# A change to a kernel

A Trainium2 kernel in raw Bass. Each change is traced through the code before it is run; then its result is given, and at the end why.

## The inputs

From the reference program:

~~~python
D_MODEL = 1024
BATCH = 1
SEQ = 256
DEPTH = 2
HEAD_DIM = 64
D_MIX = D_MODEL
GROUP_W = D_MIX // 4
N_HEADS_A = GROUP_W // HEAD_DIM
N_HEADS_B = GROUP_W // HEAD_DIM
N_GROUPS_C = 4
N_GROUPS_D = 4
MOBA_BLOCK = 256
MOBA_TOPK = 3
QBLOCK = 128
ROPE_THETA = 500000.0
ROPE_DIM = HEAD_DIM // 4
SGU_CHUNK = 128
POOL_WINDOWS = (2, 4, 8, 16)
D_FF = 2816
CONV_WIDTH = 3
DN_ALPHA = (2 * DEPTH) ** 0.25
DN_BETA = (8 * DEPTH) ** -0.25
LN_EPS = 1e-5
IN_SIZES = (GROUP_W, GROUP_W, GROUP_W, GROUP_W, GROUP_W, GROUP_W, N_HEADS_B, GROUP_W, GROUP_W, GROUP_W)
IN_SPLITS = tuple(int(s) for s in np.cumsum(IN_SIZES)[:-1])
N_IN = int(sum(IN_SIZES))
CHUNK = 64
DN_HEADS = 8
DN_DK = 128
DN_DV = 128
DN_WIDTH = DN_HEADS * DN_DK
CONV_K = 4
SA_HEADS = 8
SA_HD = 128
SA_WIDTH = SA_HEADS * SA_HD
IDX_HEADS = 8
IDX_HD = 64
TOPK_MAX = 256
Q_BLOCK = 128
XA_HEADS = 4
XA_HD = 256
XA_WIDTH = XA_HEADS * XA_HD
N_MEM = 256
ROPE_DIV = 4
D_FF_2 = ((8 * D_MODEL // 3 + 255) // 256) * 256
def setup_inputs(seed=0):
    out = dict(first_inputs(seed))
    for name, value in second_inputs(seed + 1).items():
        if name != "x":
            out[name + "_2"] = value
    return out
def setup_inputs(seed=0):
    import zlib
    import numpy as np
    out = dict(_drawn_inputs(seed))
    spreads = {}
    factors = {'b_forget': 33.104,
     'sgu_ln_g': 3.576,
     'sgu_ln_b': 5.495,
     'norm_mem_2': 8.0,
     'dn_norm_2': 14.483,
     'norm_final_2': 8.074,
     'norm_ffn_2': 5.857}
    for name, (base, spread) in spreads.items():
        noise = np.random.default_rng([zlib.crc32(name.encode()), seed]).standard_normal(out[name].shape)
        drawn = base * np.exp(spread * noise) if base else spread * noise
        out[name] = __import__('jax').numpy.asarray(drawn.astype(out[name].dtype))
    for name, factor in factors.items():
        out[name] = (out[name] * factor).astype(out[name].dtype)
    return out
~~~

## The kernel

This version passes the check below. Parts that the changes do not touch are left out, as marked.

~~~python
from contextlib import ExitStack
import numpy as np
import concourse.bass as bass
from concourse import mybir
F32 = mybir.dt.float32
F32R = mybir.dt.float32r
I32 = mybir.dt.int32
ALU = mybir.AluOpType
ACT = mybir.ActivationFunctionType
AX_X = mybir.AxisListType.X
P = 128
T = 256
# ... lines 13 to 15 left out
DEPTH = 2
# ... lines 17 to 35 left out
    at, out = 0, {}
# ... lines 37 to 65 left out
    at = t[None, None, None, :]
# ... lines 67 to 102 left out
    def step(self, ins):
        self.n += 1
        ins.then_inc(self.sem, 1)
        self.eng.wait_ge(self.sem, self.n)
# ... lines 107 to 174 left out
    def up(self, name, *key, by=1):
        sem = self.handle(name)
        assert (name, *key) not in self.value, (name, key)
        self.count[BOTH_BLOCKS.get(name, name)] += by
        self.value[(name, *key)] = self.count[BOTH_BLOCKS.get(name, name)]
        return sem, by
    def at(self, name, *key):
        sem = self.handle(name)
        return sem, (self.known[(name, *key)] if self.known else 1)
class Area:
    def __init__(self, nc, start, end):
        self.nc, self.at, self.end = nc, start, end
# ... lines 187 to 207 left out
class Stream:
    def __init__(self, sig, raw, hi, lo, units):
        self.sig, self.raw, self.hi, self.lo, self.units = sig, raw, hi, lo, units
        self.sources, self.halves, self.ends, self.begun, self.hooks = [], [], {}, {}, {}
# ... lines 212 to 227 left out
    def send(self, sp, upto):
        sig = self.sig
        for n in range(self.sent, min(upto, len(self.sources))):
            source, count, last = self.sources[n]
            if n >= RAWS:
                sp.wait_ge(*sig.at("low", self.sources[n - RAWS][2]))
            sp.dma_start(self.raw[:, n % RAWS, 0:count * HW], source).then_inc(*sig.up(f"loaded{n % RAWS}", n, by=16))
            self.sent = n + 1
# ... lines 236 to 238 left out
        sig = self.sig
# ... lines 240 to 248 left out
        sig = self.sig
# ... lines 250 to 253 left out
    def act(self, act, pos):
        for q in range(self.at_act, pos // 2 + 1):
            for h in (range(HALVES) if q == 0 else (q + HALVES - 1,)):
                self.high(act, h)
            if q in self.ends and self.ends[q].act is not None:
                self.ends[q].act(act)
        self.at_act = max(self.at_act, pos // 2 + 1)
# ... lines 261 to 269 left out
    def dve(self, dve, pos):
        for q in range(self.at_dve, pos // 2 + 1):
            if q in self.ends and self.ends[q].dve is not None:
                self.ends[q].dve(dve)
            if ("dve", q) in self.hooks:
                self.hooks["dve", q](dve)
        self.at_dve = max(self.at_dve, pos // 2 + 1)
    def pe(self, pe, pos):
        sig = self.sig
# ... lines 279 to 316 left out
class Mixer1:
    def __init__(self, net, l):
        self.net, self.l = net, l
# ... lines 320 to 323 left out
        sig = net.sig
        def copied(name, dst, bank, unit):
            def act(act):
                act.wait_ge(*sig.at("product", unit().last))
                act.activation(dst, bank[:, :].rearrange("p (i t) -> p i t", i=2), ACT.Copy).then_inc(*sig.up("in_out", l, name))
# ... lines 329 to 349 left out
        def fm(name, bank, act, need=(), halves=2):
# ... lines 351 to 362 left out
        for n, (k, after) in enumerate(((4, "sgu"), (6, "pool"), (0, "A"), (2, "B"))):
# ... lines 364 to 371 left out
        self.units = [u[n] for n in ("gate", "cvdp", "cu", "aq", "ak", "bq", "bk", "abv", "o0", "o1", "o2", "o3")]
        self.groups = [("A", 0, self.aqk, 0, 0), ("A", 1, self.aqk, 0, 0), ("B", 0, self.bqk, 2, 256), ("B", 1, self.bqk, 2, 256)]
    def at(self, half):
        return 2 * (self.u["gate"].first + half)
    def pe(self, pe):
        net, l, sig = self.net, self.l, self.net.sig
        K, main, m = net.K, net.main, net.mem1
# ... lines 379 to 383 left out
        def scores(g):
            name, qt, qk, y0, v0 = self.groups[g]
            nk, q0 = (qt + 1) * P, qt * P
# ... lines 387 to 492 left out
    def act(self, act):
        net, l, sig = self.net, self.l, self.net.sig
        main, m = net.main, net.mem1
        def exponentials(g):
            name, qt, qk, y0, v0 = self.groups[g]
            nk = (qt + 1) * P
# ... lines 499 to 504 left out
        def turned_copy(g):
            name, qt, qk, y0, v0 = self.groups[g]
            n = 4 * (qt + 1)
            act.wait_ge(*sig.at("turned", l, g))
            act.activation(m["pt"][g][:, :, :], net.t1[g][:, 0:n * P].rearrange("p (n q) -> p n q", n=n), ACT.Copy
                           ).then_inc(*sig.up("turned_copy", l, g))
# ... lines 511 to 523 left out
        act.activation(lf[:, 2, :], lf[:, 1, :], ACT.Exp, scale=-1.0).then_inc(*sig.up("forget_exp", l))
# ... lines 525 to 530 left out
        act.wait_ge(*sig.at("banded", l))
# ... lines 532 to 537 left out
        for i in range(2):
            act.activation(net.ys[0][:, 6 + i, :], net.pool_bank[:, i * 256:(i + 1) * 256], ACT.Copy,
                           scale=net.prm(l, "pool_scale")[:, i:i + 1]).then_inc(*sig.up("y_high", l, "pool", i))
        main.act(act, self.at(13))
        high("sgu", 0, net.ys[0][:, 4:6, :], m["sgu"][:, :, :], ("sgu_done", l))
        main.act(act, self.at(14))
        exponentials(0)
# ... lines 545 to 553 stand in the diff
        main.act(act, self.at(20))
        weighted_high(0)
        turned_copy(2)
# ... lines 557 to 565 left out
        net, l, sig = self.net, self.l, self.net.sig
        main, m = net.main, net.mem1
# ... lines 568 to 573 left out
    def dve(self, dve):
        net, l, sig = self.net, self.l, self.net.sig
        K, main, m, prm = net.K, net.main, net.mem1, net.prm
        step = net.dve_chain.step
        lf = m["lf"]
        y, ab, lg = lf[:, 0, :], lf[:, 1, :], lf[:, 2, :]
        def weigh(g):
            name, qt, qk, y0, v0 = self.groups[g]
            nk = (qt + 1) * P
            sm = m["sm"][g][:, :, 0:nk]
            v = net.s1[g][:, 0:4 * nk].rearrange("p (h k) -> p h k", h=4)
            if name == "B":
                mask = m["forget"][:, qt, :, 0:nk]
            else:
                mask = K("causal").rearrange("p (q k) -> p q k", q=2)[:, qt:qt + 1, 0:nk].to_broadcast([P, 4, nk])
# ... lines 589 to 591 left out
            dve.tensor_tensor(sm, v, mask, ALU.add).then_inc(*sig.up("masked", l, g))
# ... lines 593 to 595 left out
        def normalise(g):
            name, qt, qk, y0, v0 = self.groups[g]
            nk = (qt + 1) * P
            sm = m["sm"][g][:, :, 0:nk]
            dve.wait_ge(*sig.at("exped", l, g))
            step(dve.reciprocal(m["rc"][:, g, :], m["sum"][:, g, :]))
            dve.tensor_tensor(sm, sm, m["rc"][:, g, :].unsqueeze(2).to_broadcast([P, 4, nk]), ALU.mult
                              ).then_inc(*sig.up("normed", l, g))
# ... lines 604 to 648 left out
        for i in range(2):
            dve.scalar_tensor_tensor(net.ys[1][:, 6 + i, :], net.pool_bank[:, i * 256:(i + 1) * 256],
                                     prm(l, "pool_scale")[:, i:i + 1], net.ys[0][:, 6 + i, :].bitcast(F32),
                                     ALU.mult, ALU.subtract).then_inc(*sig.up("y_low", l, "pool", 1 - i))
# ... lines 653 to 664 left out
        for i in range(2):
            dve.tensor_tensor(net.ys[1][:, 4 + i, :], m["sgu"][:, i, :], net.ys[0][:, 4 + i, :].bitcast(F32), ALU.subtract
# ... lines 667 to 676 stand in the diff
            c = slice(qt * P, (qt + 1) * P)
            dve.wait_ge(*sig.at("y_high", l, name, qt))
            dve.tensor_tensor(net.ys[1][:, y0:y0 + 2, c], net.o1[g % 2][:, 0:256].rearrange("p (i q) -> p i q", i=2),
                              net.ys[0][:, y0:y0 + 2, c].bitcast(F32), ALU.subtract).then_inc(*sig.up("y_low", l, name, qt))
        main.dve(dve, self.at(27))
class Feed1:
    def __init__(self, net, l):
        self.net, self.l = net, l
        sig, chunk, m = net.sig, net.chunk1, net.mem1
# ... lines 686 to 688 left out
        self.units = []
        ready = net.norm_ready("ln1", l)
        def conv_unit(n, i, val):
# ... lines 692 to 694 left out
            view = bank[:, :].rearrange("p (i t) -> p i t", i=2)
# ... lines 696 to 711 left out
            def act(act):
                act.wait_ge(*sig.at("product", u.last))
                if n >= 3:
                    act.wait_ge(*(sig.at("hid", l, (n - 3) // 2) if (n - 3) % 2 else sig.at("silu", l, (n - 3) // 2)))
                for j in range(2):
                    ins = act.activation(cb[:, j, :], view[:, j, :], ACT.Identity, scale=taps[:, 2, c0 + j:c0 + j + 1],
                                         bias=bias[:, c0 + j:c0 + j + 1])
                ins.then_inc(*sig.up("affine", l, n))
                if n:
                    late(act, n - 1)
                if n == 21:
                    late(act, n)
# ... lines 724 to 745 left out
            def dve(dve):
                dve.wait_ge(*sig.at("hid_high", l, i))
                dve.tensor_tensor(net.hs1[1][:, 2 * (i % 3):2 * (i % 3) + 2, :], m["hid"][:, i % 2, :, :],
                                   net.hs1[0][:, 2 * (i % 3):2 * (i % 3) + 2, :].bitcast(F32), ALU.subtract
                                   ).then_inc(*sig.up("hid_low", l, i))
# ... lines 751 to 766 left out
        net, l = self.net, self.l
# ... lines 768 to 772 left out
    def end(self):
# ... lines 774 to 783 stand in the diff
    def __init__(self, net, key, l, y, after, last):
        self.net, self.key, self.l, self.y, self.after, self.last = net, key, l, y, after, last
        self.tb = [net.bank[i] for i in range(4)]
        self.more = ("o" if key == "ln1" else "down", l)
    def end(self):
        return 2 * (self.after().last + 1)
    def pe(self, pe):
        net, sig, k_l = self.net, self.net.sig, (self.key, self.l)
# ... lines 792 to 803 left out
        net, sig, k_l = self.net, self.net.sig, (self.key, self.l)
# ... lines 805 to 818 left out
    def dve(self, dve):
        net, sig, k_l = self.net, self.net.sig, (self.key, self.l)
        step = net.dve_chain.step
        net.main.dve(dve, self.end())
        for tt in range(TT):
            for half in range(2):
                c = slice(half * HALF, (half + 1) * HALF)
                if tt == TT - 1 and half == 1:
                    dve.wait_ge(*sig.at("product", self.after().last))
                else:
                    dve.wait_ge(*sig.at("summed", self.more, tt, half))
# ... lines 830 to 836 left out
        for tt in range(TT):
# ... lines 838 to 840 left out
            for half in range(2):
# ... lines 842 to 852 left out
                ins.then_inc(*sig.up("x_final", 2 * tt + half))
        if self.last:
            dve.wait_ge(*sig.at("x_final", 3))
# ... lines 856 to 866 left out
    def pool(self, pool):
        net, sig, k_l = self.net, self.net.sig, (self.key, self.l)
# ... lines 869 to 873 left out
        for tt in range(TT):
            for half in range(2):
                c = slice(half * HALF, (half + 1) * HALF)
                net.main.pool(pool, self.end() + 2 * (4 if self.key == "ln1" else 2) * (2 * tt + half))
                pool.wait_ge(*sig.at("xn", *k_l, tt, half))
                net.pool_chain.step(pool.tensor_tensor(net.xtok[:, tt, c], net.xn[:, tt, c], rows[:, 0, c], ALU.mult))
                pool.tensor_tensor(net.xtok[:, tt, c], net.xtok[:, tt, c], rows[:, 1, c], ALU.add
# ... lines 881 to 886 stand in the diff
            sp.dma_start(net.ln_rows[self.key][:, :, :], net.ln_dram(1, self.key)).then_inc(
                *sig.up("ln_rows_" + self.key, 1, by=16))
# ... lines 889 to 899 left out
class Norm2:
    def __init__(self, net, key, l, after=None, more=None):
        self.net, self.key, self.l, self.after, self.more = net, key, l, after, more
        self.tb = [net.bank[i] for i in range(4)]
        self.gain = net.prm2(l, key)
    def end(self):
        return 2 * (self.after().last + 1)
    def pe(self, pe):
        net, sig, k_l = self.net, self.net.sig, (self.key, self.l)
# ... lines 909 to 918 left out
    def act(self, act):
        net, sig, k_l = self.net, self.net.sig, (self.key, self.l)
# ... lines 921 to 927 left out
        for i in range(4):
            act.wait_ge(*sig.at("turned_x", *k_l, i))
            for j in range(2):
                k = 2 * i + j
                ins = act.activation(net.xs[0][:, k, :], self.tb[i][:, j * T:(j + 1) * T], ACT.Copy,
                                     scale=self.gain[:, k:k + 1])
            ins.then_inc(*sig.up("x_turned_high", *k_l, i))
    def dve(self, dve):
        net, sig, k_l = self.net, self.net.sig, (self.key, self.l)
        step = net.dve_chain.step
        if self.after is not None:
            net.main.dve(dve, self.end())
        for tt in range(TT):
            for half in range(2):
                c = slice(half * HALF, (half + 1) * HALF)
                if self.after is not None:
                    if tt == TT - 1 and half == 1:
                        dve.wait_ge(*sig.at("product", self.after().last))
# ... lines 946 to 971 left out
    def sp(self, sp):
        return
class Final:
    def __init__(self, net, after, more):
        self.net, self.after, self.more = net, after, more
    def end(self):
        return 2 * (self.after().last + 1)
# ... lines 979 to 981 left out
        net, sig, main = self.net, self.net.sig, self.net.main
# ... lines 983 to 996 left out
        net, sig = self.net, self.net.sig
        step = net.dve_chain.step
# ... lines 999 to 1022 left out
    def sp(self, sp):
        net, sig = self.net, self.net.sig
        net.main.send(sp, len(net.main.sources))
        sp.wait_ge(*sig.at("turned_x", "norm_ffn", DEPTH - 1, 3))
        sp.dma_start(net.mem2["gain"][:, :], net.a["norm_final"].to_broadcast([P, D])).then_inc(*sig.up("gain_loaded", by=16))
        for tt in range(TT):
            for half in range(2):
                c = slice(half * HALF, (half + 1) * HALF)
                sp.wait_ge(*sig.at("finished", tt, half))
                sp.dma_start(net.out[tt * P:(tt + 1) * P, c], net.xn2[:, tt, c]).then_inc(*sig.up("stored", tt, half, by=16))
        sp.wait_ge(*sig.at("stored", 1, 1))
class Feed2:
    def __init__(self, net, l):
        self.net, self.l = net, l
        sig, chunk, m = net.sig, net.chunk2, net.mem2
        ready = net.norm_ready("norm_ffn", l)
        self.units, self.down = [], []
# ... lines 1040 to 1052 left out
            def act(act):
                act.wait_ge(*sig.at("product", u.last))
                if i >= 2:
                    act.wait_ge(*sig.at("hid", "second", l, i - 2))
                act.activation(m["gates"][:, i % 2, :, :], bank[:, :].rearrange("p (i t) -> p i t", i=2), ACT.Silu
                               ).then_inc(*sig.up("silu", "second", l, i))
                if i:
                    high(act, i - 1)
            def dve(dve):
                if i:
                    low(dve, i - 1)
# ... lines 1064 to 1068 left out
            def act(act):
                if i == 10:
                    high(act, i)
            def dve(dve):
                dve.wait_ge(*sig.at("product", u.last))
                dve.wait_ge(*sig.at("silu", "second", l, i))
                if i >= 2:
                    dve.wait_ge(*sig.at("hid_low", "second", l, i - 2))
                dve.tensor_tensor(m["hid"][:, i % 2, :, :], m["gates"][:, i % 2, :, :],
                                  bank[:, :].rearrange("p (i t) -> p i t", i=2), ALU.mult).then_inc(*sig.up("hid", "second", l, i))
                if i == 10:
                    low(dve, i)
# ... lines 1081 to 1090 left out
        net, l = self.net, self.l
# ... lines 1092 to 1095 left out
    def end(self):
        return 2 * (self.units[-1].last + 1)
    def pe(self, pe):
        self.net.main.pe(pe, self.end())
    def act(self, act):
        self.net.main.act(act, self.end() - (2 * HALVES if self.l == DEPTH - 1 else 0))
    def dve(self, dve):
        self.net.main.dve(dve, self.end())
    def pool(self, pool):
        self.net.main.pool(pool, self.end())
class Mixer2:
    def __init__(self, net, l):
        self.net, self.l = net, l
        sig, chunk, m = net.sig, net.chunk2, net.mem2
        xs, bank = net.xs, net.bank
# ... lines 1111 to 1114 left out
        def add(name, layout, x, banks_used, release, act=None, dve=None, parts=None, **more):
# ... lines 1116 to 1145 left out
            def act(act):
                act.wait_ge(*sig.at("product", u[name].last))
                if c >= 2:
                    act.wait_ge(*sig.at("silu2", l, c - 2))
                for j in range(2):
                    ins = act.activation(cb[:, j, :], two(b)[:, j, :], ACT.Copy, scale=taps[:, 3, c0 + j:c0 + j + 1])
                ins.then_inc(*sig.up("affine2", l, c))
                if before is not None:
                    silu(act, before)
            def dve(dve):
                dve.wait_ge(*sig.at("affine2", l, c))
                for tap in (1, 2, 3):
                    for j in range(2):
                        ins = dve.scalar_tensor_tensor(cb[:, j, tap:T], two(b)[:, j, 0:T - tap], taps[:, 3 - tap, c0 + j:c0 + j + 1],
                                                       cb[:, j, tap:T], ALU.mult, ALU.add)
                    if tap < 3:
                        net.dve_chain.step(ins)
                ins.then_inc(*sig.up("tapped2", l, c))
# ... lines 1164 to 1168 left out
            def act(act):
                act.wait_ge(*sig.at("product", u[name].last))
                act.activation(dst, two(b), ACT.Silu).then_inc(*sig.up("in_out2", l, name))
                if before is not None:
                    silu(act, before)
            add(name, "features", xs, [b], ("in_out2", l, name), act=act)
        b, before = 5, None
        for hf in range(2):
# ... lines 1177 to 1184 left out
            def act(act):
                act.wait_ge(*sig.at("product", u[name].last))
                act.activation(dst, two(b), ACT.Copy).then_inc(*sig.up("in_out2", l, name))
# ... lines 1188 to 1191 left out
            def act(act):
                act.wait_ge(*sig.at("product", u[name].last))
                for tt in range(TT):
                    ins = act.activation(dst[:, tt, :], bank[bs[tt]][:, :], ACT.Copy)
                ins.then_inc(*sig.up("in_out2", l, name))
# ... lines 1197 to 1237 left out
            def act(act):
                if k == 2 and n == 3:
                    merged_high(act, 3)
            def dve(dve):
                acc, gate = m["acc"][:, 2 * n:2 * n + 2, :], m["gate"][:, n % 2, :, :]
                dve.wait_ge(*sig.at("product", u[name].last))
                dve.wait_ge(*sig.at("gated", l, k, n))
                if k == 0:
                    dve.scalar_tensor_tensor(acc, gate, 1.0, two(b), ALU.add, ALU.mult).then_inc(*sig.up("merged", l, k, n))
                else:
                    net.dve_chain.step(dve.scalar_tensor_tensor(gate, gate, 1.0, two(b), ALU.add, ALU.mult))
                    dve.tensor_tensor(acc, acc, gate, ALU.add).then_inc(*sig.up("merged", l, k, n))
                if k == 2 and n:
                    merged_low(dve, n - 1)
                if k == 2 and n == 3:
                    merged_low(dve, 3)
# ... lines 1254 to 1277 left out
        for n in range(4):
            self.order.append(f"out{n}")
            u[f"out{n}"] = Unit([(chunk(l, f"out{n}"), 2)], (2 * n, n == 3), [v[:, 2 * n:2 * n + 2, :] for v in m["ms"]],
# ... lines 1281 to 1299 stand in the diff
        for name, gap in gaps:
            at += gap
            out[name] = at
        return out
    def at(self, half):
        return 2 * (self.u["sm"].first + half)
    def step_at(self, hf, name):
        return self.at(0) + self.steps[hf][name]
    def rope_hooks(self, name, dst, j, perm, cos, sin):
        net, l, sig, m = self.net, self.l, self.net.sig, self.net.mem2
# ... lines 1310 to 1316 left out
        def dve(dve):
            self.turn_pair(dve, dst, j, rot[:, :].rearrange("p (i t) -> p i t", i=2), cos, sin)
        self.u[name].hooks = {("pe", 2): pe, ("dve", 3): dve}
    def turn_pair(self, dve, raw, j, rot, cos, sin):
        net, l, sig, m = self.net, self.l, self.net.sig, self.net.mem2
# ... lines 1322 to 1326 left out
        dve.tensor_tensor(r, rot, sin.unsqueeze(1).to_broadcast([P, w, T]), ALU.mult).then_inc(*sig.up("rot_read", l, j))
# ... lines 1328 to 1331 left out
        net, l, sig = self.net, self.l, self.net.sig
        K, main, m, bank = net.K, net.main, net.mem2, net.bank
# ... lines 1334 to 1357 left out
        for hf in range(2):
# ... lines 1359 to 1405 left out
        net, l, sig = self.net, self.l, self.net.sig
        K, main, m, bank = net.K, net.main, net.mem2, net.bank
# ... lines 1408 to 1467 left out
    def solve_pe(self, pe, hf):
        net, l, sig = self.net, self.l, self.net.sig
        K, main, m, bank = net.K, net.main, net.mem2, net.bank
        h = m["half"]
        yd, cp = bank[0:2], bank[2:4]
        both = [slice(c * CH, (c + 1) * CH) for c in range(2)]
# ... lines 1474 to 1480 left out
        for lv in range(1, 6):
# ... lines 1482 to 1501 left out
        for g in range(2):
# ... lines 1503 to 1506 left out
            mm.then_inc(*sig.up("solved", l, hf, g))
# ... lines 1508 to 1512 left out
        net, l, sig = self.net, self.l, self.net.sig
        K, main, m, bank = net.K, net.main, net.mem2, net.bank
# ... lines 1515 to 1554 left out
    def index_pe(self, pe, qt, half):
        net, l, sig, m = self.net, self.l, self.net.sig, self.net.mem2
        nk = (qt + 1) * P
        net.main.pe(pe, self.at(half))
        if qt == 0:
            pe.wait_ge(*sig.at("roped2", l, 10))
            pe.wait_ge(*sig.at("o_dn", l, 1, 1))
        else:
            pe.wait_ge(*sig.at("in_out2", l, "sv1"))
        for h in range(8):
            r = slice((h % 2) * 64, (h % 2 + 1) * 64)
            mm = pe.matmul(net.index[qt][h % 2][:, (h // 2) * nk:(h // 2 + 1) * nk], m["iq"][r, h // 2, qt * P:(qt + 1) * P],
                           m["ik"][r, 0:nk], start=True, stop=True)
        mm.then_inc(*sig.up("index_scored", l, qt))
    def scores_pe(self, pe, g):
        net, l, sig, m = self.net, self.l, self.net.sig, self.net.mem2
        qt, h0 = g // 2, 4 * (g % 2)
        nk = (qt + 1) * P
# ... lines 1573 to 1578 stand in the diff
        mm.then_inc(*sig.up("scored2", l, g))
    def turn_pe(self, pe, g):
        net, l, sig, m = self.net, self.l, self.net.sig, self.net.mem2
# ... lines 1582 to 1589 left out
        net, l, sig, m = self.net, self.l, self.net.sig, self.net.mem2
        qt, h0 = g // 2, 4 * (g % 2)
# ... lines 1592 to 1600 left out
        net, l, sig, m = self.net, self.l, self.net.sig, self.net.mem2
# ... lines 1602 to 1609 left out
        net, l, sig, m = self.net, self.l, self.net.sig, self.net.mem2
# ... lines 1611 to 1617 left out
        net, l, sig, m = self.net, self.l, self.net.sig, self.net.mem2
# ... lines 1619 to 1628 left out
    def act(self, act):
        net, l, sig = self.net, self.l, self.net.sig
        K, main, m, bank = net.K, net.main, net.mem2, net.bank
        def key_log(hf, j, b):
            act.wait_ge(*sig.at("key_sum", l, hf, j))
            act.activation(m["keys"][:, j, :, :], bank[b][:, :].rearrange("p (i t) -> p i t", i=2), ACT.Ln, bias=K("eps")
                           ).then_inc(*sig.up("key_logged", l, hf, j))
# ... lines 1636 to 1645 stand in the diff
        act.activation(m["beta"][:, :], m["small"][:, 0, :], ACT.Exp, scale=-1.0).then_inc(*sig.up("beta_exp", l))
        act.activation(m["ea"][:, :], net.prm2(l, "a_log")[0:8, :], ACT.Exp).then_inc(*sig.up("alog", l))
        act.wait_ge(*sig.at("absed2", l))
        act.activation(m["lf2"][:, :], m["ab2"][:, :], ACT.Exp, scale=-1.0).then_inc(*sig.up("decay_exp", l))
# ... lines 1650 to 1653 left out
        act.activation(m["rowq"][:, 3, :], m["ab2"][:, :], ACT.Exp, scale=-1.0).then_inc(*sig.up("ged", l))
# ... lines 1655 to 1658 left out
        for hf in range(2):
# ... lines 1660 to 1710 left out
    def chain_act(self, act, hf, key_log):
        net, l, sig = self.net, self.l, self.net.sig
        K, main, m, bank = net.K, net.main, net.mem2, net.bank
# ... lines 1714 to 1742 left out
        for tt in range(TT):
# ... lines 1744 to 1748 left out
            act.activation(m["o_ms"][:, pr], m["o_ms"][:, pr], ACT.Exp, scale=-0.5).then_inc(*sig.up("o_root", l, hf, tt))
# ... lines 1750 to 1754 left out
    def index_act(self, act, qt):
        net, l, sig, m = self.net, self.l, self.net.sig, self.net.mem2
        nk = (qt + 1) * P
        act.wait_ge(*sig.at("index_scored", l, qt))
        if qt:
            act.wait_ge(*sig.at("index_summed", l, 0))
# ... lines 1761 to 1764 left out
    def exponentials(self, act, g):
        net, l, sig, m = self.net, self.l, self.net.sig, self.net.mem2
        act.wait_ge(*sig.at("shifted2", l, g))
        nk = m["sm"][g].shape[2]
        for h in range(4):
            src = m["sm"][g][:, h, :] if g < 4 else net.dense[g - 4][:, h * T:(h + 1) * T]
            ins = act.activation(m["sm"][g][:, h, :], src, ACT.Exp, bias=m["mx2"][:, g, h:h + 1],
                                 scale=P ** -0.5 if g < 4 else T ** -0.5, accum_out=m["sum2"][:, g, h:h + 1])
        ins.then_inc(*sig.up("exped2", l, g))
    def turned_copy(self, act, g):
        net, l, sig, m = self.net, self.l, self.net.sig, self.net.mem2
        n = m["pt"][g].shape[1]
        src = net.sparse[g] if g < 4 else net.dense[g - 4]
        act.wait_ge(*sig.at("turned2", l, g))
        act.activation(m["pt"][g][:, :, :], src[:, 0:n * P].rearrange("p (n q) -> p n q", n=n), ACT.Copy
                       ).then_inc(*sig.up("turned_copy2", l, g))
    def attended(self, g):
        net, m = self.net, self.net.mem2
# ... lines 1783 to 1789 left out
        l, sig = self.l, self.net.sig
        src, pair, key = self.attended(g)
        act.wait_ge(*sig.at("weighted2", l, g))
        act.activation(pair[0], src, ACT.Copy).then_inc(*sig.up("o_high", l, *key))
    def weighted_low(self, dve, g):
        l, sig = self.l, self.net.sig
        src, pair, key = self.attended(g)
        dve.wait_ge(*sig.at("o_high", l, *key))
        dve.tensor_tensor(pair[1], src, pair[0].bitcast(F32), ALU.subtract).then_inc(*sig.up("o_low", l, *key))
    def pool(self, pool):
        self.net.main.pool(pool, 2 * (self.units[-1].last + 1))
    def dve(self, dve):
# ... lines 1802 to 1809 stand in the diff
        dve.wait_ge(*sig.at("in_out2", l, "sm"))
# ... lines 1811 to 1826 left out
        dve.tensor_tensor(ab.rearrange("p (c i) -> p c i", c=NCH), v, v[:, :, CH - 1:CH].to_broadcast([8, NCH, CH]),
                          ALU.subtract).then_inc(*sig.up("gced", l))
# ... lines 1829 to 1834 left out
        dve.tensor_copy(m["tokq"][:, :, :, :], bank[3][:, 0:TT * QTY * 8].rearrange("p (t q h) -> p t q h", t=TT, q=QTY)
                        ).then_inc(*sig.up("token_rows", l))
# ... lines 1837 to 1842 left out
        for hf in range(2):
# ... lines 1844 to 1892 left out
        self.normalise(dve, 4)
        self.normalise(dve, 5)
        main.dve(dve, self.at(104))
        self.weighted_low(dve, 4)
# ... lines 1897 to 1923 stand in the diff
        step, h, tokq = net.dve_chain.step, m["half"], m["tokq"]
# ... lines 1925 to 1928 left out
        main.dve(dve, self.step_at(hf, "spread"))
# ... lines 1930 to 1965 left out
            dve.tensor_tensor(h["at"][:, pr, :], squares(tt), h["e"][:, pr, :], ALU.mult).then_inc(*sig.up("at_made", l, hf, tt))
# ... lines 1967 to 1971 left out
        for tt in range(TT):
# ... lines 1973 to 1979 left out
            dve.tensor_tensor(h["ti"][:, pr, :], K("eye").unsqueeze(1).to_broadcast([P, 4, CH]), h["ti"][:, pr, :],
                              ALU.subtract).then_inc(*sig.up("begun", l, hf, tt))
    def solve_dve(self, dve, hf):
        net, l, sig = self.net, self.l, self.net.sig
        K, main, m, bank = net.K, net.main, net.mem2, net.bank
        step, h = net.dve_chain.step, m["half"]
        lev = K("levels").rearrange("p (l i) -> p l i", l=6)
        def four(b):
# ... lines 1988 to 2000 stand in the diff
                dve.wait_ge(*(sig.at("kept", l, hf, g, lv - 1) if lv > 1 else sig.at("t_begun", l, hf, g)))
                ins = dve.tensor_tensor(h["ti"][:, pr, :], h["ti"][:, pr, :], four(2 + g), ALU.subtract)
# ... lines 2003 to 2010 stand in the diff
    def scan_dve(self, dve, hf, unit_key):
        net, l, sig = self.net, self.l, self.net.sig
        K, main, m, bank = net.K, net.main, net.mem2, net.bank
        step, h = net.dve_chain.step, m["half"]
# ... lines 2015 to 2028 stand in the diff
                if c:
                    dve.wait_ge(*sig.at("o_done", l, hf, c - 1))
                for hh in range(4):
                    at = (c + 1) * CH - 1
# ... lines 2033 to 2038 stand in the diff
            pr = slice(4 * tt, 4 * tt + 4)
# ... lines 2040 to 2052 left out
        for tt in range(TT):
            c = slice(tt * P, (tt + 1) * P)
            hi, lo = (w[:, 4 * hf:4 * hf + 4, c] for w in m["o"][0])
            dve.wait_ge(*sig.at("o_high", l, 0, hf, tt))
            dve.tensor_tensor(lo, h["ot"][:, tt, :, :], hi.bitcast(F32), ALU.subtract).then_inc(*sig.up("o_low", l, 0, hf, tt))
# ... lines 2058 to 2069 stand in the diff
        dve.wait_ge(*sig.at("index_summed", l, qt))
    def index_mask(self, dve, qt, between):
        net, l, sig, m = self.net, self.l, self.net.sig, self.net.mem2
        step, nk = net.dve_chain.step, (qt + 1) * P
        sc, wk = m["sc"][:, 0:nk], m["wk"][:, 0:nk]
# ... lines 2075 to 2081 left out
        step(dve.tensor_scalar(m["mask"][:, qt, 0:nk], wk, -NEG, None, ALU.mult))
    def weigh(self, dve, g):
        net, l, sig, m = self.net, self.l, self.net.sig, self.net.mem2
        step = net.dve_chain.step
        sm, mx = m["sm"][g], m["mx2"][:, g, :]
        nk = sm.shape[2]
# ... lines 2088 to 2090 left out
            step(dve.tensor_tensor(sm, src, m["mask"][:, g // 2:g // 2 + 1, 0:nk].to_broadcast([P, 4, nk]), ALU.add))
# ... lines 2092 to 2095 left out
    def normalise(self, dve, g):
        net, l, sig, m = self.net, self.l, self.net.sig, self.net.mem2
        sm = m["sm"][g]
        dve.wait_ge(*sig.at("exped2", l, g))
        net.dve_chain.step(dve.reciprocal(m["rc2"][:, g, :], m["sum2"][:, g, :]))
        dve.tensor_tensor(sm, sm, m["rc2"][:, g, :].unsqueeze(2).to_broadcast([P, 4, sm.shape[2]]), ALU.mult
                          ).then_inc(*sig.up("normed2", l, g))
class Net:
    def __init__(self, nc, ctx, a, out, known):
        self.nc, self.a, self.out = nc, a, out
        self.sig = sig = Signals(nc, ctx, known)
# ... lines 2107 to 2115 left out
        self.bank = [banks(nc, f"bank{i}", i) for i in range(8)]
# ... lines 2117 to 2119 left out
        self.dve_chain, self.pool_chain = (Chain(None, sig.handle(n)) for n in ("dve_step", "pool_step"))
# ... lines 2121 to 2139 left out
    def K(self, name):
        c = CC[name]
        return self.const[:, c] if c.stop <= NCC2 else self.more[:, c.start - NCC2:c.stop - NCC2]
# ... lines 2143 to 2186 left out
    def second_memory(self, area):
        nc = self.nc
        self.mem2 = m = {}
        self.tables = area.take("tables", [P, 4, T])
        start = area.at
        def place(name, at, shape, dt=F32):
            return Area(nc, start + 1024 * at, SBUF_END).take(name, shape, dt)
# ... lines 2194 to 2201 stand in the diff
            h[n] = place(n, 32 + 4 * i, [P, NP, CH if n in SQUARES else P])[:, :, :]
            if other in SQUARES:
                h[other] = h[n]
            elif other:
                h[other] = place(other, 32 + 4 * i, [P, NP, P])[:, :, :]
# ... lines 2207 to 2236 left out
        m["tokq"] = rest.take("tokq", [P, TT, QTY, 8])
        m["half_bias"], m["m8"] = rest.take("half_bias", [P, 24]), rest.take("m8", [P, 8])
        m["mx2"], m["sum2"], m["rc2"] = (rest.take(n, [P, 6, 4]) for n in ("mx2", "sum2", "rc2"))
        m["o_ms"] = rest.take("o_ms", [P, NP])
# ... lines 2241 to 2246 stand in the diff
        return self.par[:, l, PC1[name]]
# ... lines 2248 to 2269 left out
    def run(self):
        nc, sig, a, main, const = self.nc, self.sig, self.a, self.main, self.const
        xT = self.xn[:, :, :].rearrange("p t (k c) -> p (t k) c", c=T)
        with nc.Block() as block:
            @block.sync
            def _(sp):
                sp.dma_start(xT, a["xT"]).then_inc(*sig.up("x_loaded", by=16))
                main.send(sp, 3)
                sp.dma_start(self.par[:, 0, :], a["par1"][0]).then_inc(*sig.up("par_loaded", 0, by=16))
                sp.dma_start(const[:, 0:NCC0], a["const"][:, 0:NCC0]).then_inc(*sig.up("const_loaded", by=16))
                main.send(sp, 5)
                sp.dma_start(self.more[:, :], a["const"][:, NCC2:NCC]).then_inc(*sig.up("more_loaded", by=16))
                sp.dma_start(self.mem1["rows"][:, :, :], a["rows1"].rearrange("(o l) n -> o l n", o=1).to_broadcast([P, DEPTH, 512])
                             ).then_inc(*sig.up("rows_loaded", by=16))
                main.send(sp, 7)
                sp.dma_start(self.xtok[:, :, :], a["x"].rearrange("(t p) d -> p t d", p=P)).then_inc(*sig.up("x_tok_loaded", by=16))
                main.send(sp, 9)
                for key in ("ln1", "ln2"):
                    sp.dma_start(self.ln_rows[key][:, :, :], self.ln_dram(0, key)).then_inc(*sig.up("ln_rows_" + key, 0, by=16))
                sp.dma_start(self.par[:, 1, :], a["par1"][1]).then_inc(*sig.up("par_loaded", 1, by=16))
# ... lines 2290 to 2296 stand in the diff
                for s in self.stages:
# ... lines 2298 to 2387 left out
~~~

## The check

Each version is built for the chip and then run in the instruction-level simulator with its race detector on. The run must end, and the outputs must be finite and agree with the reference within bounds. A version can fail by a data race, a semaphore race, a deadlock, NaN or inf, wrong values, a read of memory that it has not written, or a refusal by the build. The simulator fills memory that was never written with NaN and refuses most reads of bytes that still belong to an earlier tile.

## Change 1, to the kernel above

~~~diff
--- before.py
+++ after.py
@@ -545,9 +545,9 @@
         main.act(act, self.at(16))
         exponentials(1)
         main.act(act, self.at(17))
+        turned_copy(0)
+        main.act(act, self.at(18))
         exponentials(2)
-        main.act(act, self.at(18))
-        turned_copy(0)
         main.act(act, self.at(19))
         turned_copy(1)
         exponentials(3)
@@ -667,10 +667,10 @@
                               ).then_inc(*sig.up("y_low", l, "sgu", i))
         weigh(1)
         normalise(0)
+        normalise(1)
         weigh(2)
-        normalise(1)
+        normalise(2)
         weigh(3)
-        normalise(2)
         normalise(3)
         for g in range(4):
             name, qt, qk, y0, v0 = self.groups[g]
@@ -774,10 +774,49 @@
         return 2 * (self.units[-1].last + 1)
     def pe(self, pe):
         self.net.main.pe(pe, self.end())
+    def after_unit(self, n):
+        return 2 * (self.units[n].last + 1)
+    def sp(self, sp):
+        net, sig, m = self.net, self.net.sig, self.net.mem2
+        return
     def act(self, act):
-        self.net.main.act(act, self.end())
+        net, sig, m, main = self.net, self.net.sig, self.net.mem2, self.net.main
+        if self.l == DEPTH - 1:
+            main.act(act, self.after_unit(16))
+            act.wait_ge(*sig.at("reduced"))
+            act.activation(net.tables[:, 2:4, :], m["angle"][:, :, :], ACT.Sin).then_inc(*sig.up("sined", 0))
+            act.activation(m["half_sine"][:, :, :], m["angle"][:, :, :], ACT.Sin, scale=0.5).then_inc(*sig.up("sined", 1))
+        main.act(act, self.end())
     def dve(self, dve):
-        self.net.main.dve(dve, self.end())
+        net, sig, m, main = self.net, self.net.sig, self.net.mem2, self.net.main
+        if self.l == DEPTH - 1:
+            step = net.dve_chain.step
+            magic = 1.5 * 2.0 ** 23
+            c1 = 6.28125
+            c2 = float((np.float32(2 * np.pi - c1).view(np.int32) // 4096 * 4096).astype(np.int32).view(np.float32))
+            c3 = 2 * np.pi - c1 - c2
+            pos, a, k, h = m["pos"][:, :], m["angle"][:, :, :], m["turns"][:, :, :], m["half_sine"][:, :, :]
+            main.dve(dve, self.after_unit(4))
+            dve.wait_ge(*sig.at("pos_loaded"))
+            step(dve.tensor_copy(pos, m["turns"][:, 0, :].bitcast(I32)))
+            for j in range(2):
+                ins = dve.tensor_scalar(a[:, j, :], pos, net.K("freq")[:, j:j + 1], None, ALU.mult)
+            step(ins)
+            main.dve(dve, self.after_unit(7))
+            step(dve.tensor_scalar(k, a, 1.0 / (2 * np.pi), magic, ALU.mult, ALU.add))
+            step(dve.tensor_scalar(k, k, magic, None, ALU.subtract))
+            main.dve(dve, self.after_unit(10))
+            for c in (c1, c2):
+                step(dve.scalar_tensor_tensor(a, k, -c, a, ALU.mult, ALU.add))
+            main.dve(dve, self.after_unit(13))
+            step(dve.scalar_tensor_tensor(a, k, -c3, a, ALU.mult, ALU.add))
+            dve.tensor_scalar(a, a, 3.1415925, -3.1415925, ALU.min, ALU.max).then_inc(*sig.up("reduced"))
+            main.dve(dve, self.after_unit(19))
+            dve.wait_ge(*sig.at("sined", 1))
+            step(dve.tensor_tensor(h, h, h, ALU.mult))
+            main.dve(dve, self.after_unit(22))
+            step(dve.tensor_scalar(net.tables[:, 0:2, :], h, -2.0, 1.0, ALU.mult, ALU.add))
+        main.dve(dve, self.end())
     def pool(self, pool):
         self.net.main.pool(pool, self.end())
 class Norm1:
@@ -881,6 +920,11 @@
                                    ).then_inc(*sig.up("x_tok", *k_l, 2 * tt + half))
     def sp(self, sp):
         net, sig = self.net, self.net.sig
+        if self.key == "ln1" and self.l == DEPTH - 1:
+            net.main.send(sp, net.main.halves[self.after().last][0] + 1)
+            sp.wait_ge(*sig.at("banded", self.l))
+            sp.dma_start(net.mem2["turns"][:, 0, :].bitcast(I32), net.a["positions"].to_broadcast([P, T])
+                         ).then_inc(*sig.up("pos_loaded", by=16))
         net.main.send(sp, net.main.halves[self.after().last][0] + 1 + (5 if self.last else 12 if self.key == "ln1" else 9))
         if self.l == 0:
             sp.wait_ge(*sig.at("x_tok", self.key, 0, 3))
@@ -1281,19 +1325,15 @@
                                 [net.y[:, tt * D:(tt + 1) * D] for tt in range(TT)], [("merged_low", l, n)], more=("out", l))
         u["out0"].need = u["out0"].need + [("gated", l, 1, 3), ("merged", l, 1, 3)]
         self.units = [u[n] for n in self.order]
-        self.steps = [self.places(0, 32), self.places(1, 76)]
+        self.steps = [self.places(0, 32), self.places(1, 79)]
     def sp(self, sp):
         net, l, sig, m = self.net, self.l, self.net.sig, self.net.mem2
-        if l == 0:
-            sp.wait_ge(*sig.at("x_final", 3))
-            sp.dma_start(m["turns"][:, 0, :].bitcast(I32), net.a["positions"].to_broadcast([P, T])
-                         ).then_inc(*sig.up("pos_loaded", by=16))
         net.main.send(sp, net.main.halves[self.u["sm"].first + 76][0])
         sp.wait_ge(*sig.at("scored2", l, 3))
         sp.dma_start(m["mem"], net.a["mem"].rearrange("(t p) d -> p t d", p=P)).then_inc(*sig.up("mem_loaded", l, by=16))
     def places(self, hf, start):
         gaps = ([("spread", 0), ("spread_e", 2 if hf == 0 else 1), ("k0", 2 if hf == 0 else 1), ("k1", 1), ("v0", 1), ("v1", 1), ("q0", 1), ("q1", 1), ("beta", 1),
-                 ("g0", 1), ("g1", 1), ("lower0", 2), ("lower1", 1)] + [(f"{n}{lv}", 1) for lv in range(1, 6) for n in ("y", "c")]
+                 ("g0", 1), ("g1", 1), ("lower0", 2), ("lower1", 1)] + [(f"{n}{lv}", 2 if hf == 0 and f"{n}{lv}" in ("c1", "y3", "c4") else 1) for lv in range(1, 6) for n in ("y", "c")]
                 + [("solved", 1)] + [(f"{n}{c}", g) for c in range(NCH) for n, g in (("w", 2), ("o", 1))]
                 + [("tail0", 4), ("tail1", 1)])
         at, out = start, {}
@@ -1573,6 +1613,8 @@
         pe.wait_ge(*sig.at("relued", l, qt))
         if g == 0:
             pe.wait_ge(*sig.at("roped2", l, 8))
+        if g == 3:
+            pe.wait_ge(*sig.at("index_summed", l, 1))
         for h in range(4):
             mm = pe.matmul(net.sparse[g][:, h * nk:(h + 1) * nk], m["sq"][:, h0 + h, qt * P:(qt + 1) * P], m["sk"][:, h0 + h, 0:nk],
                            start=True, stop=True)
@@ -1636,10 +1678,6 @@
             act.wait_ge(*sig.at("key_logged", l, hf, j))
             act.activation(m["keys"][:, j, :, :], m["keys"][:, j, :, :], ACT.Exp, scale=-0.5
                            ).then_inc(*sig.up("key_inverse", l, hf, j))
-        if l == 0:
-            act.wait_ge(*sig.at("reduced"))
-            act.activation(net.tables[:, 2:4, :], m["angle"][:, :, :], ACT.Sin).then_inc(*sig.up("sined", 0))
-            act.activation(m["half_sine"][:, :, :], m["angle"][:, :, :], ACT.Sin, scale=0.5).then_inc(*sig.up("sined", 1))
         main.act(act, self.at(2))
         act.preload_act_table_set("natural_log_exp_and_others")
         act.wait_ge(*sig.at("in_out2", l, "sm"))
@@ -1802,8 +1840,6 @@
         net, l, sig = self.net, self.l, self.net.sig
         K, main, m, bank = net.K, net.main, net.mem2, net.bank
         step, prm = net.dve_chain.step, net.prm2
-        if l == 0:
-            self.angles(dve)
         dve.tensor_scalar(m["half_bias"][:, :], prm(l, "b_gate"), 0.5, None, ALU.mult).then_inc(*sig.up("half_bias", l))
         y, ab, lf, small, rowq = m["y2"][:, :], m["ab2"][:, :], m["lf2"][:, :], m["small"], m["rowq"]
         dve.memset(m["on2"][:, :], 1.0).then_inc(*sig.up("ones_set2", l))
@@ -1897,27 +1933,6 @@
         main.dve(dve, self.at(105))
         self.weighted_low(dve, 5)
         main.dve(dve, 2 * (self.units[-1].last + 1))
-    def angles(self, dve):
-        net, sig, m = self.net, self.net.sig, self.net.mem2
-        K, step = net.K, net.dve_chain.step
-        magic = 1.5 * 2.0 ** 23
-        c1 = 6.28125
-        c2 = float((np.float32(2 * np.pi - c1).view(np.int32) // 4096 * 4096).astype(np.int32).view(np.float32))
-        c3 = 2 * np.pi - c1 - c2
-        pos, a, k, h = m["pos"][:, :], m["angle"][:, :, :], m["turns"][:, :, :], m["half_sine"][:, :, :]
-        dve.wait_ge(*sig.at("pos_loaded"))
-        step(dve.tensor_copy(pos, m["turns"][:, 0, :].bitcast(I32)))
-        for j in range(2):
-            ins = dve.tensor_scalar(a[:, j, :], pos, K("freq")[:, j:j + 1], None, ALU.mult)
-        step(ins)
-        step(dve.tensor_scalar(k, a, 1.0 / (2 * np.pi), magic, ALU.mult, ALU.add))
-        step(dve.tensor_scalar(k, k, magic, None, ALU.subtract))
-        for c in (c1, c2, c3):
-            step(dve.scalar_tensor_tensor(a, k, -c, a, ALU.mult, ALU.add))
-        dve.tensor_scalar(a, a, 3.1415925, -3.1415925, ALU.min, ALU.max).then_inc(*sig.up("reduced"))
-        dve.wait_ge(*sig.at("sined", 1))
-        step(dve.tensor_tensor(h, h, h, ALU.mult))
-        step(dve.tensor_scalar(net.tables[:, 0:2, :], h, -2.0, 1.0, ALU.mult, ALU.add))
     def prepare_dve(self, dve, hf, unit_key):
         net, l, sig = self.net, self.l, self.net.sig
         K, main, m, bank = net.K, net.main, net.mem2, net.bank
@@ -1988,13 +2003,12 @@
             return bank[b][:, 0:T].rearrange("p (n i) -> p n i", n=4)
         main.dve(dve, self.step_at(hf, "lower1"))
         for lv in range(1, 6):
-            main.dve(dve, self.step_at(hf, f"y{lv}"))
             for g in range(2):
                 pr = slice(4 * g, 4 * g + 4)
                 dve.wait_ge(*sig.at("lower", l, hf, g, lv))
                 dve.tensor_tensor(h["y"][:, pr, :], four(g), lev[:, lv:lv + 1, :].to_broadcast([P, 4, CH]), ALU.mult
                                   ).then_inc(*sig.up("masked2", l, hf, g, lv))
-            main.dve(dve, self.step_at(hf, f"c{lv}"))
+            main.dve(dve, self.step_at(hf, f"y{lv}"))
             for g in range(2):
                 pr = slice(4 * g, 4 * g + 4)
                 dve.wait_ge(*sig.at("cross", l, hf, g, lv))
@@ -2003,8 +2017,8 @@
                 if lv < 5:
                     ins = dve.tensor_tensor(h["t"][:, pr, :], h["t"][:, pr, :], four(g), ALU.subtract)
                 ins.then_inc(*sig.up("kept", l, hf, g, lv))
+            main.dve(dve, self.step_at(hf, f"c{lv}"))
         dve.memset(h["st"][:, 0, :, :], 0.0).then_inc(*sig.up("state", l, hf, 0))
-        main.dve(dve, self.step_at(hf, "solved"))
         for g in range(2):
             dve.wait_ge(*sig.at("solved", l, hf, g))
             dve.tensor_copy(h["u"][:, 4 * g:4 * g + 4, :], bank[g][:, :].rearrange("p (n i) -> p n i", n=4)).then_inc(*sig.up("u_kept", l, hf, g))
@@ -2015,14 +2029,13 @@
         z = m["set"][hf][3]
         for c in range(NCH):
             tt, r = c // 2, slice((c % 2) * CH, (c % 2 + 1) * CH)
-            main.dve(dve, self.step_at(hf, f"w{c}"))
             dve.wait_ge(*sig.at("ws", l, hf, c))
             if c == 0:
                 for g in range(2):
                     dve.wait_ge(*sig.at("u_kept", l, hf, g))
             dve.tensor_tensor(h["vn"][r, :, :], h["u"][r, tt * 4:tt * 4 + 4, :], bank[0][r, :].rearrange("p (h d) -> p h d", h=4),
                               ALU.subtract).then_inc(*sig.up("vnew", l, hf, c))
-            main.dve(dve, self.step_at(hf, f"o{c}"))
+            main.dve(dve, self.step_at(hf, f"w{c}"))
             if c + 1 < NCH:
                 dve.wait_ge(*sig.at("k_done", l, hf, c))
                 dve.wait_ge(*sig.at("state", l, hf, c))
@@ -2033,6 +2046,7 @@
                     ins = dve.scalar_tensor_tensor(h["st"][:, (c + 1) % 2, hh, :], h["st"][:, c % 2, hh, :], h["ge"][:, hh, at:at + 1],
                                                    bank[2][:, hh * P:(hh + 1) * P], ALU.mult, ALU.add)
                 ins.then_inc(*sig.up("state", l, hf, c + 1))
+            main.dve(dve, self.step_at(hf, f"o{c}"))
             if hf == 0:
                 unit_key(1, c)
         for tt in range(TT):
@@ -2058,12 +2072,12 @@
     def index_sum(self, dve, qt):
         net, l, sig, m = self.net, self.l, self.net.sig, self.net.mem2
         step, nk = net.dve_chain.step, (qt + 1) * P
-        sc = m["sc"][:, 0:nk]
+        sc, summed = m["sc"][:, 0:nk], net.index_sums[qt][:, 0:nk]
         mask = net.K("chunk_causal").rearrange("p (q k) -> p q k", q=2)[:, qt, 0:nk]
         dve.wait_ge(*sig.at("relued", l, qt))
         for h in range(8):
-            ins = dve.scalar_tensor_tensor(sc, m["r"][qt][:, (h % 2) * 4 + h // 2, :], m["tokq"][:, qt, 4, h:h + 1],
-                                           mask if h == 0 else sc, ALU.mult, ALU.add)
+            ins = dve.scalar_tensor_tensor(sc if h == 7 else summed, m["r"][qt][:, (h % 2) * 4 + h // 2, :],
+                                           m["tokq"][:, qt, 4, h:h + 1], mask if h == 0 else summed, ALU.mult, ALU.add)
             if h < 7:
                 step(ins)
         ins.then_inc(*sig.up("index_summed", l, qt))
@@ -2194,8 +2208,8 @@
         def pair(name, at):
             return [place(f"{name}_{n}", at + 8 * i, [P, KD, T], F32R)[:, :, :] for i, n in enumerate(("hi", "lo"))]
         m["set"] = [[place(f"{n}_set{hf}", 16 * hf + 4 * i, [P, 4, T])[:, :, :] for i, n in enumerate("qkvz")] for hf in range(2)]
-        m["pos"], m["turns"] = place("pos", 16, [P, T]), place("turns", 17, [P, 2, T])
-        m["angle"], m["half_sine"] = place("angle", 19, [P, 2, T]), place("half_sine", 21, [P, 2, T])
+        m["pos"], m["turns"] = place("pos", 0, [P, T]), place("turns", 1, [P, 2, T])
+        m["angle"], m["half_sine"] = place("angle", 3, [P, 2, T]), place("half_sine", 5, [P, 2, T])
         m["half"] = h = {}
         for i, (n, other) in enumerate((("kb", "w"), ("kd", None), ("vb", "u"), ("at", None), ("mt", "sq"), ("ti", None), ("e", "t"),
                                         ("es", "y"))):
@@ -2241,6 +2255,7 @@
         m["mem_bn"], m["mem_mv"] = rest.take("mem_bn", [P, TT, 2, 6]), rest.take("mem_mv", [P, TT, 2])
         m["mem_ms"], m["mem_rs"] = rest.take("mem_ms", [P, TT]), rest.take("mem_rs", [P, TT])
         self.index = [[self.bank[0], self.bank[1]], [banks(nc, "index2", 2, 2), banks(nc, "index6", 6, 2)]]
+        self.index_sums = [self.bank[2], self.bank[7]]
         self.sparse = [self.bank[0], self.bank[1], self.index[1][0], self.index[1][1]]
         self.dense = [banks(nc, "dense0", 0, 2), self.index[1][0]]
     def prm(self, l, name):
@@ -2290,7 +2305,7 @@
                 sp.dma_start(const[:, NCC0:NCC2], a["const"][:, NCC0:NCC2]).then_inc(*sig.up("const_rest", by=16))
                 sp.dma_start(self.par2[:, :, :], a["par2"].rearrange("l p n -> p l n")).then_inc(*sig.up("par2_loaded", by=16))
                 for s in self.stages:
-                    if isinstance(s, (Norm1, Norm2, Mixer2, Final)):
+                    if isinstance(s, (Norm1, Feed1, Norm2, Mixer2, Final)):
                         s.sp(sp)
             @block.tensor
             def _(pe):
~~~

### Trace

1. The diff, in order.
- Mixer1.act: `turned_copy(0)` goes before `exponentials(2)`.
- Mixer1.dve: `normalise(1)` goes before `weigh(2)`, and `normalise(2)` before `weigh(3)`.
- Feed1: gains `sp` (returns at once), `after_unit`, two Sin activations, and the angle reduction at l = 1, spread over units 4 to 22.
- Norm1.sp: for "ln1" at l = 1, loads positions into `turns` after `banded`.
- Mixer2: start 76 becomes 79, three gaps of `places(0)` become 2, and the position DMA goes.
- scores_pe: g = 3 waits for `index_summed, l, 1`.
- Mixer2.act and Mixer2.dve: lose the Sin block and `angles`.
- solve_dve and scan_dve: `main.dve` calls move after the step's own work.
- index_sum: partial sums go to PSUM bank 2 (qt 0) or 7 (qt 1).
- Memory: `pos`, `turns`, `angle`, `half_sine` move from 16..22 to 0..6. `Feed1` joins the SP stage list.

2. Mixer1: can the new order close a cycle? ACT runs exp 1, turned_copy 0, exp 2, turned_copy 1, exp 3. DVE runs weigh 1, normalise 0, 1, weigh 2, normalise 2, weigh 3, normalise 3. `normalise(1)` needs exped 1, which ACT emits before turned_copy 0. turned_copy 0 needs `turned` 0, which needs normed 0, already issued. exp 2 needs masked 2, which DVE reaches after normalise 1. normalise 2 needs exped 2, whose ACT predecessor is turned_copy 0. turned_copy 1 needs normed 1, earlier still. The printed chain is acyclic. PE's own order is left out.

3. Do semaphore values shift? `masked`, `normed`, `exped` and `turned_copy` are separate names, and within each the order g = 0, 1, 2, 3 is unchanged. `Signals.up` counts per name, so every recorded value stays the same.

4. Angle code: dependencies. The DMA writes `turns[:, 0, :]` and raises `pos_loaded` by 16. DVE waits for it, copies to `pos`, and steps. It multiplies twice into `a` and steps on the second; ACT and DVE instructions complete in order on their queues, so the count on the last covers both. Every link k, k, c1, c2, c3 is a `step`, and the clamp follows the step of c3. `reduced` is raised by the clamp. ACT waits for it at unit 16, after DVE's unit 13 position. DVE waits for `sined` 1 at unit 19. The square and the table write are both stepped. Could DVE block ACT before unit 16? No: DVE needs nothing from the Sin before unit 19.

5. Each signal once? `up` asserts a key is new. The DMA is guarded by `self.key == "ln1" and self.l == DEPTH - 1`; the reduction and Sin by `self.l == DEPTH - 1`; the old sites are deleted. `reduced`, `sined` 0 and 1 and `pos_loaded` each occur once.

6. Legality: `c2` uses np and the copy to `pos` uses `I32`, both present. `net.mem2` is read when the stage runs, after construction. The Feed1 `sp` exists before the isinstance list calls it. Unit index 22 asks for at least 23 units; the conv loop has n up to 21 (`if n == 21`) plus down units, so 22 exists.

7. Is the storage free? `place` gives KiB offsets: pos 0..1, turns 1..3, angle 3..5, half_sine 5..7, disjoint. Feed1 still uses mem1, so an overlap would be a fault. The layout of mem1 is left out; the wait for `banded` at l = 1 shows the load is tied to the end of a Mixer1 read. Nothing printed shows a Feed1 buffer at these offsets. `tables` is taken ahead of `start`; whether mem1 overlaps it is left out too.

8. Reuse of 0..7 by Mixer2: q_set0 is 0..4 and k_set0 4..8. The first ACT write there waits for `product` of a Mixer2 unit. That product needs the norm's low halves, made by DVE long after the stepped table write that last reads `half_sine`. The ACT reads of `angle` precede on the same engine, and DVE waited for `sined` 1. Closed.

9. `net.K("freq")` is now read in Feed1. Which constant range holds it is left out. The SP queue issues `const_rest` before the stages, but issue is not completion, as the Trainium skill's DMA page says. This stays a residual risk.

10. Places by hand, hf 0: spread 32, spread_e 34, k0 36, q1 41, beta 42, g0 43, g1 44, lower0 46, lower1 47. Ten levels plus three extra give c5 = 60, solved 61, w0 63, o3 73, tail0 77, tail1 78. The next half starts at 79, one past tail1, just as 76 followed 75. hf 1 ends 3 later, at 120. `main.act`, `main.dve` and `main.pe` only take maxima of positions, so a smaller target is a no-op.

11. The late `main.dve` calls: DVE waits for `lower` and `cross` before its stream reaches y. At lv = 1 the stream stands at lower1 = 47 while PE may be at y1 = 48 or c1 = 50. Two positions are one q, so the lag is about one or two q. At w0 the DVE lag is 60 against 63. A deadlock would need PE, inside that span, to require a DVE release from it. The units rotate banks (`b` differs) and a features unit spans several q, so none is visible; the PE order is partly left out.

12. index_sum operands: `m["r"]` is SBUF, the scalar is SBUF, and `summed` is the only PSUM input. The Trainium skill's PSUM page allows one tensor input from PSUM and a 4-byte write. At h = 0 the input is the mask in SBUF and the output PSUM; h = 1..6 go PSUM to PSUM, each stepped; h = 7 writes `sc` in SBUF, so `index_mask` still reads `sc`.

13. Bank 7, qt 1: index scores filled banks 2-3 and 6-7, and DVE waits for `relued` 1, so ACT has finished reading. The next writer is `sparse[3]`, 4 × 256 fp32 over banks 6-7, and the new wait for `index_summed` 1 closes it. g = 2 uses banks 2-3, a different place.

14. Bank 2, qt 0: earlier users include the scan products. `index_pe(0)` waits for `o_dn, l, 1, 1` and writes only banks 0 and 1. The next writer is `index_pe(1)` into 2-3, which waits for `in_out2 sv1`, not `index_summed` 0. Could it run during the sums? Scores g = 0 wait for `roped2` 8, a DVE rope; if that rope and the scores stand between, DVE order covers it. Those positions are left out, so this is the sharpest open access, and no printed line makes it unordered.

15. Weighing: no printed line gives a certain failure. The candidates are bank 2 against `index_pe(1)`, the aliasing of 0..7 KiB with live mem1, and the wait for `freq`. The riskiest new access with a visible close is bank 7, ordered by `pe.wait_ge(*sig.at("index_summed", l, 1))`. The forecast is a pass, with a race as the main alternative.

Verdict before the run: it passes the check (chance of passing: 71 in 100).

### Result

The version failed with a data race.

~~~text
PsumBankConflict: PSUM bank conflict (core 0): PE WRITE(index2) and the earlier DVE READ(bank2) both use PSUM bank 2, partitions 0-31, and nothing orders them: the earlier instruction is DVE instruction #768 and engine PE is only synchronized with DVE instructions through #760.
Prior Instruction I-21669 : DVE TensorScalarPtr wait:S[dve_step]>=203 out=[dt.float32@sc_158_set:[[256, 128], [1, 128]]] in=[dt.float32@index0_156_set+896:[[1024, 128], [1, 128]], dt.float32@tokq_190_set+39:[[80, 128], [1, 1]], dt.float32@bank2_set:[[512, 128], [1, 128]]] op0=AluOpType.mult reverse0=False op1=AluOpType.add reverse1=False apply_transpose=False is_tensor_scalar_addr=False is_scalar_tensor_tensor=True is_tensor_tensor_scan=False negate_second_output=False  update:S[index_summed]++1
Current Instruction I-7605 :  PE Matmult wait:S[in_out]>=41 out=[dt.float32@index2_set:[[1024, 128], [1, 256]]] in=[dt.float32@ik_150_set:[[256, 64], [1, 256]], dt.float32@iq_154_set+128:[[1024, 64], [1, 128]]] start_tensor_calc=True stop_tensor_calc=True tile_size=(64, 128) tile_position=(0, 0) 
~~~

## Trying a fix

Step 14 found this access. DVE #768 is the h = 7 instruction of `index_sum(0)`: it reads `bank2` and raises `index_summed`. PE I-7605 is `index_pe(1)` writing `index2`, after `in_out` >= 41, ordered only through DVE #760. The write needs a wait for `index_summed` 0.

~~~diff
--- before.py
+++ after.py
@@ -1602,4 +1602,5 @@
         else:
             pe.wait_ge(*sig.at("in_out2", l, "sv1"))
+            pe.wait_ge(*sig.at("index_summed", l, 0))
         for h in range(8):
             r = slice((h % 2) * 64, (h % 2 + 1) * 64)
~~~

The last sum raises `index_summed` after its read of bank 2, so the new wait orders every matmul of `index_pe(1)` behind all eight sums. No count changes. The sums wait for `relued` 0, which does not need the second index scores, and PE already waits for DVE #760, so a cycle is unlikely. The left-out DVE and ACT positions, and a second conflict hidden behind this one, remain the risks. Chance of passing: 85 in 100.

The patched version passed the check.

The pass confirms that waiting for `index_summed` 0 closes the reported conflict; the patched version was not run on a chip. It cures the fault and keeps the whole change. The wait is needed, since the h = 7 sum reads bank 2, and it gives up the overlap of the second index scores with the first sums. The forecast that a cycle was unlikely rested partly on left-out positions, and the run ended.

## Why change 1 failed

The deciding rule is on the Trainium skill's PSUM page: two engines must not use one bank and quadrant with nothing ordering them. In the original kernel `index_sum` kept its sums in SBUF `sc`, so nothing in PSUM needed protecting there. A chip is exposed too: a matmul could replace a partial sum, or overlap a DVE access and raise `PSUM_COLLISION`. No run on a chip shows it.

The trace in hindsight. Step 14 found the right pair and quoted the right wait, then let it go: "if that rope and the scores stand between, DVE order covers it", and "no printed line makes it unordered". The first assumed that `roped2` 8 follows the sums and that those scores come before `index_pe(1)`, which nothing printed says. The second turned the burden round, since an order needs a line that makes it.

The printed code pointed the other way. `in_out2` for sv1 is likely raised by an ACT copy. The printed waits on `index_summed` 0 are DVE's own, at the end of `index_sum`, which holds back only DVE, and the one in `index_act`, after `index_scored` 1, which comes after the PE write and cannot hold it back. Step 13 applied the correct test to bank 7, where the change had added a wait for g = 3; bank 2 had no matching line.

Step 15 then listed the pair only as a candidate and forecast a pass. Its other two candidates, the 0..7 KiB reuse and `freq`, stand unchanged in the patched version, and no run reports them. The position counts of step 10 recount correctly. Step 11 has a slip that plays no part here: in `solve_dve` only the wait for `lower` comes before `main.dve(dve, self.step_at(hf, f"y{lv}"))`; the wait for `cross` comes after it and before the call for `c{lv}`.

To carry over. When a change moves a temporary into a PSUM bank, find the accesses of every other engine to the same bank and quadrants, reads as well as writes, before and after its use, and require an order for each. For a later access that means a wait, direct or through other engines' waits, that cannot pass until the temporary's last access is done. A wait on a signal that does not depend on that last access does not count, and a wait added for one of two such banks does not cover an access to the other that the engine issues before that wait.
